# A change to a kernel

A Trainium2 kernel in raw Bass. Each change is traced through the code before it is run; then its result is given, and at the end why.

## The inputs

From the reference program:

~~~python
D_MODEL = 1024
BATCH = 1
SEQ = 256
DEPTH = 2
DEC_BATCH = 8
DEC_SEQ = 1
PAST_LEN = 2048
PAGE_SIZE = 128
D_A = D_MODEL // 2
D_B = D_MODEL // 2
CONV_A = 3
CONV_B = 31
D_IN = 3 * D_A + 2 * D_B
POOL_WINDOWS = (2, 4, 8, 16)
N_POOL = len(POOL_WINDOWS)
POOL_GROUP = D_MODEL // N_POOL
POOL_CTX = max(POOL_WINDOWS) - 1
D_FF = 2816
N_EXPERTS = 8
TOP_K = 2
D_FF_EXPERT = 3584
MOE_BLOCK = 128
N_EVEN = (DEPTH + 1) // 2
N_ODD = DEPTH // 2
EPS = 1e-6
kernel_name = "hybrid_conv_pool_moe_adaln_step"
_drawn_inputs = setup_inputs
def setup_inputs(seed: int = 0) -> dict:
    key = jax.random.key(seed)
    ks = jax.random.split(key, 32)
    f32 = jnp.float32
    nrm = lambda k, s, sc: jax.random.normal(k, s, f32) * sc
    D = D_MODEL
    return {
        "x_prompt": nrm(ks[0], (BATCH, SEQ, D), 1.0),
        "x_sample": nrm(ks[1], (DEC_BATCH, DEC_SEQ, D), 1.0),
        "state_a": nrm(ks[2], (N_EVEN, DEC_BATCH, CONV_A - 1, D_A), 1.0),
        "state_b": nrm(ks[3], (N_EVEN, DEC_BATCH, CONV_B - 1, D_B), 0.5),
        "state_c": nrm(ks[4], (N_ODD, DEC_BATCH, POOL_CTX, D), 1.0),
        "c_prompt": nrm(ks[5], (BATCH, D), 1.0),
        "c_sample": nrm(ks[6], (DEC_BATCH, D), 1.0),
        "w_ada": nrm(ks[7], (DEPTH, D, 6 * D), 0.5 * D ** -0.5),
        "b_ada": nrm(ks[8], (DEPTH, 6 * D), 0.02),
        "norm_mix": 1.0 + nrm(ks[9], (DEPTH, D), 0.02),
        "norm_ffn": 1.0 + nrm(ks[10], (DEPTH, D), 0.02),
        "norm_out": 1.0 + nrm(ks[11], (D,), 0.02),
        "w_in": nrm(ks[12], (N_EVEN, D, D_IN), D ** -0.5),
        "w_conv_a": nrm(ks[13], (N_EVEN, CONV_A, D_A), CONV_A ** -0.5),
        "w_conv_b": nrm(ks[14], (N_EVEN, CONV_B, D_B), CONV_B ** -0.5),
        "b_conv_b": nrm(ks[15], (N_EVEN, D_B), 0.02),
        "ln_b_g": 1.0 + nrm(ks[16], (N_EVEN, D_B), 0.02),
        "ln_b_b": nrm(ks[17], (N_EVEN, D_B), 0.02),
        "w_out": nrm(ks[18], (N_EVEN, D_A + D_B, D), (D_A + D_B) ** -0.5),
        "w_ffn_gate": nrm(ks[19], (N_EVEN, D, D_FF), D ** -0.5),
        "w_ffn_up": nrm(ks[20], (N_EVEN, D, D_FF), D ** -0.5),
        "w_ffn_down": nrm(ks[21], (N_EVEN, D_FF, D), D_FF ** -0.5),
        "w_pool": nrm(ks[22], (N_ODD, N_POOL, POOL_GROUP, POOL_GROUP), POOL_GROUP ** -0.5),
        "pool_scale": 1.0 + nrm(ks[23], (N_ODD, D), 0.1),
        "w_router": nrm(ks[24], (N_ODD, D, N_EXPERTS), D ** -0.5),
        "b_router": nrm(ks[25], (N_ODD, N_EXPERTS), 0.01),
        "w_exp_gate": nrm(ks[26], (N_ODD, N_EXPERTS, D, D_FF_EXPERT), D ** -0.5),
        "w_exp_up": nrm(ks[27], (N_ODD, N_EXPERTS, D, D_FF_EXPERT), D ** -0.5),
        "w_exp_down": nrm(ks[28], (N_ODD, N_EXPERTS, D_FF_EXPERT, D), D_FF_EXPERT ** -0.5),
    }
def setup_inputs(seed=0):
    import zlib
    import numpy as np
    out = dict(_drawn_inputs(seed))
    spreads = {}
    factors = {'norm_out': 22.027,
     'b_conv_b': 8.0,
     'ln_b_g': 24.739,
     'ln_b_b': 27.187,
     'norm_ffn': 5.357,
     'pool_scale': 9.843,
     'b_router': 8.0}
    for name, (base, spread) in spreads.items():
        noise = np.random.default_rng([zlib.crc32(name.encode()), seed]).standard_normal(out[name].shape)
        drawn = base * np.exp(spread * noise) if base else spread * noise
        out[name] = __import__('jax').numpy.asarray(drawn.astype(out[name].dtype))
    for name, factor in factors.items():
        out[name] = (out[name] * factor).astype(out[name].dtype)
    return out
~~~

## The kernel

This version passes the check below. Parts that the changes do not touch are left out, as marked.

~~~python
from contextlib import ExitStack
import concourse.bass as bass
from concourse import mybir
F32 = mybir.dt.float32
I32 = mybir.dt.int32
ALU = mybir.AluOpType
ACT = mybir.ActivationFunctionType
AX_X = mybir.AxisListType.X
P = 128
D = 1024
DT = D // P
NP = 256
NS = 8
NT = NP + NS
# ... lines 15 to 21 left out
FT = DFF // P
NE = 8
DFE = 3584
EPS = 1e-6
UNIT = 2048
RING = 14
# ... lines 28 to 36 stand in the diff
HALF_BLOCKS = 3 * D // BLK
def schedule():
    steps = [("ada", 0, b) for b in range(HALF_BLOCKS)]
    b = HALF_BLOCKS
    for i, blk in enumerate(IN_ORDER):
        steps.append(("in", blk))
        for _ in range(2 if i == len(IN_ORDER) - 1 else 1):
            steps.append(("ada", 0, b))
            b += 1
    steps += [("mid",), ("out", 0), ("out", 1), ("norm1",)]
    for i in range(FFN_STEPS):
# ... lines 48 to 53 stand in the diff
    units = []
    def block(w, c0, cols=BLK):
        rows = w.shape[0] // P
        for k0 in range(0, rows, 4):
            kn = min(4, rows - k0)
            units.append((w[k0 * P:(k0 + kn) * P, c0:c0 + cols].rearrange("(k p) n -> p k n", p=P), kn, cols))
    for step in schedule():
        if step[0] == "ada":
            block(w_ada[step[1]], step[2] * BLK)
        elif step[0] in ("in", "out", "down"):
            block({"in": w_in, "out": w_out, "down": w_down}[step[0]][0], step[1] * BLK)
        elif step[0] in ("gate", "up"):
            c0 = step[1] * BLK
# ... lines 67 to 72 stand in the diff
    u += [("state_b0", 2), ("state_b1", 3), ("state_a", 4), ("ssq0", 5)]
    turn = [0]
    def tiles(labels):
        for label in labels:
# ... lines 77 to 83 left out
        elif step[0] in ("out", "down"):
            tiles(f"{step[0]}{4 * step[1] + t}" for t in range(4))
        elif step[0] in ("gate", "up"):
# ... lines 87 to 99 left out
    seen, plan = [0] * 8, {}
    for label, b in u:
        seen[b] += 1
        plan[label] = (b, seen[b])
    return plan, seen
def build(nc, x_prompt, x_sample, state_a, state_b, state_c, c_prompt, c_sample, w_ada, b_ada, norm_mix,
          norm_ffn, norm_out, w_in, w_conv_a, w_conv_b, b_conv_b, ln_b_g, ln_b_b, w_out, w_ffn_gate,
          w_ffn_up, w_ffn_down, w_pool, pool_scale, w_router, b_router, w_exp_gate, w_exp_up, w_exp_down,
          y_prompt, y_sample, new_a_prompt, new_a_sample, new_b_prompt, new_b_sample, new_c_prompt,
# ... lines 109 to 115 stand in the diff
            return ctx.enter_context(nc.sbuf_tensor(name, shape, dt))
        def sem(name):
            return ctx.enter_context(nc.semaphore(name))
        bank = [ctx.enter_context(nc.psum_tensor(f"bank{b}", [P, 512], F32)) for b in range(8)]
        filled = [sem(f"bank{b}_filled") for b in range(8)]
# ... lines 121 to 126 stand in the diff
        BIG = sb("BIG", [P, FT * NT])
        MIX = sb("MIX", [P, 4224])
        xT = sb("xT", [P, DT, NT])
        def cut(region, at, *dims):
            n = 1
            for m in dims:
                n *= m
            v = region[:, at:at + n]
            if len(dims) == 2:
                return v.rearrange("p (a b) -> p a b", a=dims[0])
            if len(dims) == 3:
                return v.rearrange("p (a b c) -> p a b c", a=dims[0], b=dims[1])
            return v
# ... lines 140 to 164 left out
        sumB = cut(BIG, DT * (16 + NP), DT, 16 + NP)
        state_c_rows = cut(MIX, 0, D)
        st_c = cut(MIX, 1024, DT, NS, CTX)
        diff = cut(MIX, 2048, DT, NT)
# ... lines 169 to 185 stand in the diff
        ident = sb("ident", [P, P])
        ones = sb("ones", [P, P])
        before = sb("before", [P, P])
        tri = sb("tri", [P, NE, NE])
        valid = sb("valid", [P, 3, NE])
# ... lines 191 to 198 stand in the diff
        v_ffn = vec[:, 112:128].rearrange("p (l t) -> p l t", l=2)
        v_out = vec[:, 128:136]
# ... lines 201 to 223 left out
        pos_tab = sb("pos_tab", [P, 3, 2 * NE + 1])
        cnt = sb("cnt", [P, NE])
        flag_f = sb("flag_f", [P, 2 * NE + 2])
        flag = sb("flag", [P, 2 * NE + 2], I32)
        s = {}
        def on(name):
            if name not in s:
                s[name] = sem(name)
            return s[name]
# ... lines 233 to 238 left out
        def gate_of(n):
            part = (n % 2) * 3 + 2
            return mod[:, n // 2, part * DT:(part + 1) * DT, :]
        block = ctx.enter_context(nc.Block())
        @block.sync
        def _(sp):
            sp.wait_ge(on("c_loaded"), 2 * 16)
            sp.wait_ge(on("x_loaded"), 2 * 16)
            sp.wait_ge(on("vec_loaded"), 10 * 16)
# ... lines 248 to 281 stand in the diff
            chain = [0]
            def link(ins):
                chain[0] += 1
                ins.then_inc(on("pool_chain"), 1)
                pool.wait_ge(on("pool_chain"), chain[0])
# ... lines 287 to 295 left out
            g.affine_select(out=ident[:], in_=ident[:], compare_op=ALU.not_equal, fill=1.0, base=0,
                            pattern=[[-1, P]], channel_multiplier=1)
            g.affine_select(out=before[:], in_=before[:], compare_op=ALU.is_gt, fill=0.0, base=0,
# ... lines 299 to 307 stand in the diff
            link(g.tensor_tensor(pick_sum[:], ident[:, 0:NC], ident[:, 32:32 + NC], ALU.add))
            link(g.tensor_tensor(pick_sum[:], pick_sum[:], ident[:, 64:64 + NC], ALU.add))
            g.tensor_tensor(pick_sum[:], pick_sum[:], ident[:, 96:96 + NC], ALU.add).then_inc(on("consts_ready"), 1)
# ... lines 311 to 325 left out
            for k in range(KA):
                tap = v_conv_a[:, :, k:k + 1].to_broadcast([P, CT, NP])
                dst = a_x if k else a_c
# ... lines 329 to 335 left out
            pool.wait_ge(on("a_copied"), 3 * CT)
            g.tensor_tensor(mixed[:, 0:CT, :], a_b, a_c, ALU.mult).then_inc(on("ya_ready"), 1)
# ... lines 338 to 343 stand in the diff
            g.tensor_copy(slot_row, slot_row.bitcast(I32)).then_inc(on("slots_ready"), 1)
        @block.scalar
        def _(act):
            a = nc.scalar
            chain = [0]
            def link(ins):
                chain[0] += 1
                ins.then_inc(on("act_chain"), 1)
                act.wait_ge(on("act_chain"), chain[0])
            def wait_bank(label):
                b, n = plan[label]
                act.wait_ge(filled[b], n)
                return bank[b]
            def empty(label, ins):
                ins.then_inc(emptied[plan[label][0]], 1)
# ... lines 359 to 365 left out
            at = 0
# ... lines 367 to 461 left out
            for j in range(2):
                src = wait_bank(f"state_c{j}")[:, 0:480].rearrange("p (t b k) -> p (t b) k", t=4, b=NS)
                dst = st_c[:, 4 * j:4 * j + 4].rearrange("p t b k -> p (t b) k")
# ... lines 465 to 467 left out
            for i, (what, rows) in enumerate((("prompt", CTX), ("sample", NS))):
                for j in range(2):
                    label = f"new_c_{what}{j}"
                    b, n = plan[label]
                    empty(label, a.activation(new_c_rows[0:rows, i, j * 512:(j + 1) * 512],
                                              wait_bank(label)[0:rows, :], ACT.Copy))
                    act.wait_ge(emptied[b], n)
            act.dma_start(new_c_prompt[0, 0], new_c_rows[0:CTX, 0, :]).then_inc(on("new_stored"), 16)
            act.dma_start(new_c_sample[0, :, CTX - 1, :], new_c_rows[0:NS, 1, :]).then_inc(on("new_stored"), 16)
# ... lines 477 to 482 stand in the diff
                empty(label, a.activation(h_rows[0:n, t, 0:512], wait_bank(label)[0:n, :], ACT.Copy))
            landed("rows20")
            act.sem_inc(on("rows_even"), 1)
            act.wait_ge(on("centred_logits"), 1)
# ... lines 487 to 519 stand in the diff
                act.wait_ge(on("y_turned"), 2 * t + 1)
                a.activation(y_rows[0:n, t, 0:512], bank[2 * t][0:n, :], ACT.Copy).then_inc(on("y_copied_a"), 1)
                act.wait_ge(on("y_copied_a"), t + 1)
                act.wait_ge(on("y_copied_v"), t + 1)
                dst = y_sample[:, 0, :] if t == 2 else y_prompt[0, t * P:(t + 1) * P, :]
                act.dma_start(dst, y_rows[0:n, t, :]).then_inc(on("y_stored"), 16)
# ... lines 526 to 529 left out
        def _(dve):
            v = nc.vector
            chain = [0]
            def link(ins):
                chain[0] += 1
                ins.then_inc(on("dve_chain"), 1)
                dve.wait_ge(on("dve_chain"), chain[0])
# ... lines 537 to 544 left out
            dve.sem_inc(on("x_updated"), DT)
# ... lines 546 to 584 left out
            def residual(d, src, g):
                v.scalar_tensor_tensor(xT[:, d, 0:NP], src[:, 0:NP], g[:, d, 0:1], xT[:, d, 0:NP], ALU.mult, ALU.add)
                return v.tensor_tensor(tmp8[:, d, :], src[:, NP:NT], g[:, d, 1:NC], ALU.mult)
# ... lines 588 to 669 left out
            for i, w in enumerate(WINDOWS[:-1]):
                src, dst = bufs[i % 2], bufs[(i + 1) % 2]
                d0 = 2 * (i + 1)
                link(v.tensor_tensor(dst[:, d0:, 16:], src[:, d0:, 16:], src[:, d0:, 16 - w:16 - w + NP], ALU.add))
            for i, w in enumerate(WINDOWS):
# ... lines 675 to 686 left out
                v.scalar_tensor_tensor(out[:, :, NP:NT], tmp8[:, 2 * i:2 * i + 2, :], 1.0 / w, h[:, :, NP:NT],
                                       ALU.mult, ALU.subtract).then_inc(on("diff_ready"), 1)
# ... lines 689 to 696 left out
            empty("logits", v.tensor_tensor(lg[0:NS, 2, :], src[0:NS, 2 * NE:3 * NE], b_rt[0:NS, :], ALU.add))
            landed("logits")
# ... lines 699 to 704 stand in the diff
                empty(label, v.tensor_copy(h_rows[0:n, t, 512:1024], wait_bank(label)[0:n, :]))
# ... lines 706 to 734 left out
            link(v.tensor_scalar(flag_f[:, 2 * NE + 1:2 * NE + 2], stat[:, 0:1], float(WIDE), 1.0, ALU.is_gt, ALU.add))
            v.tensor_copy(flag[:], flag_f[:]).then_inc(on("flags_ready"), 1)
            dve.wait_ge(on("pm_ready"), 1)
            v.tensor_copy(pos_tab[:, :, 0:NE], pm[:, :, 0:NE])
# ... lines 739 to 753 stand in the diff
            landed("turned")
            dve.sem_inc(on("pmT_ready"), 1)
            for kind, dst in (("pos", posb), ("wgt", wgtb)):
                for e in range(NE):
                    label = f"{kind}{e}"
                    empty(label, v.tensor_copy(dst[:, e, :], wait_bank(label)[:, 0:NT]))
# ... lines 760 to 799 stand in the diff
            dve.sem_inc(on("x_ready"), 1)
            mean_square(4)
            for d in range(DT):
                v.scalar_tensor_tensor(hT[:, d, :], xT[:, d, :], v_out[:, d:d + 1], rstd[:], ALU.mult,
                                       ALU.mult).then_inc(on("y_ready"), 1)
            for t in range(3):
                n = TILES[t][1]
                dve.wait_ge(on("y_turned"), 2 * t + 2)
                v.tensor_copy(y_rows[0:n, t, 512:1024], bank[2 * t + 1][0:n, :]).then_inc(on("y_copied_v"), 1)
        @block.tensor
        def _(pe):
            t_ = nc.tensor
# ... lines 812 to 817 left out
            def fill(label, ins):
                ins.then_inc(filled[plan[label][0]], 1)
            def unit():
                n = next_unit[0]
# ... lines 822 to 828 stand in the diff
            def turn(out, in_, rows):
                return t_.transpose(out, in_, ident[0:rows, 0:rows])
# ... lines 831 to 869 left out
            def ada_turn():
                layer, blk = waiting.pop()
                bk, n = plan[f"acc{layer}_{blk}"]
                pe.wait_ge(emptied[bk], n)
                half = blk // HALF_BLOCKS
# ... lines 875 to 931 left out
            def hid0_ready(k0):
                for t in range(k0, min(k0 + 4, FT)):
                    bk, n = plan[f"up{t}"]
# ... lines 935 to 949 left out
            for step in schedule():
                kind = step[0]
# ... lines 952 to 988 left out
            for what, c0, n in (("prompt", NP - CTX, CTX), ("sample", NP, NS)):
                for j in range(2):
                    label = f"new_c_{what}{j}"
# ... lines 992 to 997 stand in the diff
            pe.wait_ge(on("h_ready"), 4 * DT)
# ... lines 999 to 1020 left out
            for r in range(3):
                ins = t_.matmul(b[:, 3 * NE:4 * NE], ones[:], mask[:, r, :], start=False, stop=(r == 2),
                                skip_group_check=True)
# ... lines 1024 to 1030 left out
            for kind, r0 in (("pos", 0), ("wgt", NE)):
                for e in range(NE):
                    label = f"{kind}{e}"
# ... lines 1034 to 1152 stand in the diff
            ins.then_inc(on("ssq_final"), 1)
            pe.wait_ge(on("y_ready"), DT)
            for t, (c0, n) in enumerate(TILES):
# ... lines 1156 to 1165 left out
def kernel(**inputs):
# ... lines 1167 to 1172 left out
    for name in _INS:
        a = _np.ascontiguousarray(inputs[name])
        arrays[f"in_{name}_dram"] = a
        args.append(nc.dram_tensor(f"in_{name}_dram", a.shape, _mybir.dt.from_np(a.dtype), kind="ExternalInput").ap())
    for i, shape in enumerate(_OUTS):
        args.append(nc.dram_tensor(f"out_{i}_dram", shape, _mybir.dt.float32, kind="ExternalOutput").ap())
# ... lines 1179 to 1181 left out
~~~

## The check

Each version is built for the chip and then run in the instruction-level simulator with its race detector on. The run must end, and the outputs must be finite and agree with the reference within bounds. A version can fail by a data race, a semaphore race, a deadlock, NaN or inf, wrong values, a read of memory that it has not written, or a refusal by the build. The simulator fills memory that was never written with NaN and refuses most reads of bytes that still belong to an earlier tile. The race detector takes semaphore waits and drains, with what follows from them, as order. Queue order serves between TensorE's matmuls and transposes, except in the row-tile case below; on another engine it does not order a compute instruction's write after an earlier compute instruction's read, whatever the distance. It also counts as data races, when nothing orders them, two engines on one PSUM bank and 32-partition quadrant, reads included; two matmuls from different row tiles of one tiling mode into one bank and quadrant; and two Pool instructions in which different Q7 cores both read or both write the same 16 partitions, the cores being counted from each operand's start partition. A wait on an engine's compute instruction covers its earlier compute instructions. Most reads of SBUF or PSUM bytes last written under another tensor's name are refused, padding included.

## Change 1, to the kernel above

~~~diff
--- before.py
+++ after.py
@@ -28,9 +28,15 @@
 BLK = 512
 KH = 2
 NARROW, WIDE = 96, 160
-PAIRS = DFE // (2 * P)
-CHUNKS = DFE // BLK
-EXPERT_UNITS = CHUNKS * 2 * KH + PAIRS
+GRP = 32
+QUAD = 4
+SPAN = DFE // QUAD
+SPLIT = ((0, 512), (512, 384))
+GMAX = WIDE // GRP
+DQ = D // QUAD
+DOWN_UNITS = DFE // (2 * P)
+EXPERT_LOADS = 4 * DT + DOWN_UNITS
+LOAD_SEMS = EXPERT_LOADS // 2
 TILES = ((0, P), (P, P), (NP, NS))
 IN_ORDER = (4, 3, 1, 2, 0)
 FFN_STEPS = -(-DFF // BLK)
@@ -48,6 +54,22 @@
         steps += [("gate", i), ("up", i), ("ada", 1, 2 * i), ("ada", 1, 2 * i + 1)]
     steps += [("state_c",), ("down", 0), ("down", 1)]
     return steps
+def expert_loads():
+    starts, at = [], 0
+    for kind in ("gate0", "up0", "gate1", "up1", "down"):
+        n = DOWN_UNITS if kind == "down" else DT
+        size = UNIT if kind == "down" else QUAD * SPLIT[int(kind[-1])][1]
+        for i in range(n):
+            starts.append((kind, i, at, size))
+            at += size
+    assert at % (RING * UNIT) == 0 and len(starts) == EXPERT_LOADS
+    return starts, at
+LOADS, EXPERT_SPAN = expert_loads()
+def loads_before(end):
+    at = end - RING * UNIT
+    if at > 0:
+        return sum(start < at for _, _, start, _ in LOADS)
+    return -sum(start - EXPERT_SPAN >= at for _, _, start, _ in LOADS)
 def ffn_tiles(i):
     return range(4 * i, min(4 * i + 4, FT))
 def weight_stream(w_ada, w_in, w_out, w_gate, w_up, w_down, w_pool):
@@ -67,6 +89,13 @@
             block((w_gate if step[0] == "gate" else w_up)[0], c0, min(BLK, DFF - c0))
     units.append((w_pool[0].rearrange("g (k p) n -> p (g k) n", p=P), 8, 256))
     return units
+GATE_BANKS = {3: (0, 1, 2), 5: (0, 1, 2, 3, 4)}
+UP_BANKS = (3, 4, 5)
+TURN_BANKS = {3: ((6, 7, 6), (0, 1, 2)), 5: ((5, 6, 7, 5, 6), (0, 1, 2, 3, 4))}
+OUT_BANKS = {3: (6, 7), 5: (5, 6, 7)}
+PLACE_BANKS = ((3, 4, 5, 6), (7, 3, 4, 5))
+def step_of(g, groups):
+    return 1 + GMAX - groups if g == groups - 1 else 1
 def bank_uses():
     u = [("cond", 0), ("params", 1)]
     u += [(f"x{d}", (2 + d) % 8) for d in range(DT)]
@@ -109,7 +138,7 @@
           new_c_sample):
     units = weight_stream(w_ada, w_in, w_out, w_ffn_gate, w_ffn_up, w_ffn_down, w_pool)
     UNITS0 = len(units)
-    assert EXPERT_UNITS % RING == 0
+    SLOT0 = -UNITS0 % RING
     plan, bank_total = bank_uses()
     with ExitStack() as ctx:
         def sb(name, shape, dt=F32):
@@ -121,6 +150,7 @@
         emptied = [sem(f"bank{b}_emptied") for b in range(8)]
         ring = sb("ring", [P, RING, UNIT])
         ring_loaded = [sem(f"ring{s}_loaded") for s in range(RING)]
+        expert_loaded = [sem(f"expert{s}_loaded") for s in range(LOAD_SEMS)]
         ring_used = sem("ring_used")
         ROWS = sb("ROWS", [P, 3072])
         HT = sb("HT", [P, DT * NT])
@@ -169,17 +199,16 @@
         new_c_rows = ROWS[:, 0:2 * D].rearrange("p (s n) -> p s n", s=2)
         h_rows = cut(ROWS, 0, 3, D)
         xg = cut(HT, 0, DT, WIDE)
-        hid = [cut(HT, DT * WIDE + b * 2 * WIDE, 2 * WIDE) for b in range(2)]
-        outT = cut(MIX, 0, DT, WIDE)
-        out_rows = cut(MIX, 1280, D)
-        out_rows_b = cut(MIX, 2304, D)
-        pick = cut(MIX, 3328, 3, WIDE)
-        slot_row = cut(MIX, 3808, WIDE)
+        pick = cut(HT, DT * WIDE, 3, WIDE)
+        sil = cut(MIX, 0, GMAX, 512)
+        out_rows = cut(MIX, 0, GMAX, DQ)
+        slot_row = cut(MIX, GMAX * 512, WIDE)
+        hid_t = sb("hid_t", [P, 3328])
+        hidT = ([cut(hid_t, g * 512, 512) for g in range(GMAX)],
+                [cut(hid_t, 2560 + g * 384, 384) if g < 2 else cut(MIX, 2720 + (g - 2) * 384, 384) for g in range(GMAX)])
         posb = cut(BIG, 0, NE, NT)
         wgtb = cut(BIG, NE * NT, NE, NT)
-        place = cut(BIG, 2 * NE * NT, NT)
-        place_b = cut(BIG, 2 * NE * NT + NT, NT)
-        sil = [cut(BIG, 2 * NE * NT + 2 * NT + b * 2 * WIDE, 2 * WIDE) for b in range(2)]
+        place = cut(BIG, 2 * NE * NT, GMAX, NT)
         beats = cut(BIG, 5392, 3, NE, NE)
         ties = cut(BIG, 5392 + 192, 3, NE, NE)
         y_rows = h_rows
@@ -191,8 +220,8 @@
         count_i = sb("count_i", [P, 16], I32)
         count = sb("count", [P, 16])
         share = sb("share", [P, 16])
-        slot_i = sb("slot_i", [P, 4], I32)
-        slot_col = sb("slot_col", [P, 2, 2])
+        slot_i = sb("slot_i", [P, 2 * GMAX], I32)
+        slot_col = sb("slot_col", [P, 2, GMAX])
         vec = sb("vec", [P, 292])
         bada = vec[:, 0:96].rearrange("p (l t) -> p l t", l=2)
         v_mix = vec[:, 96:112].rearrange("p (l t) -> p l t", l=2)
@@ -248,34 +277,30 @@
             for n, (src, kn, cols) in enumerate(units):
                 if n >= RING:
                     sp.wait_ge(ring_used, n - RING + 1)
-                dst = ring[:, n % RING, 0:kn * cols].rearrange("p (k n) -> p k n", k=kn)
+                dst = ring[:, (n + SLOT0) % RING, 0:kn * cols].rearrange("p (k n) -> p k n", k=kn)
                 sp.dma_start(dst, src).then_inc(ring_loaded[n % RING], 16)
+            gate_v = w_exp_gate[0].rearrange("e (k p) (j c) -> e k p j c", p=P, j=QUAD)
+            up_v = w_exp_up[0].rearrange("e (k p) (j c) -> e k p j c", p=P, j=QUAD)
+            down_v = w_exp_down[0].rearrange("e (h j i p) d -> e i h p j d", h=2, j=2, p=P)
+            ring_flat = ring[:].rearrange("p s n -> p (s n)")
             def expert_units(e, base):
-                n = 0
-                def load(src, k):
-                    nonlocal n
-                    sp.wait_ge(ring_used, base + (UNITS0 - RING + 1 + n))
-                    slot = (UNITS0 + n) % RING
-                    sp.dma_start(ring[:, slot, :].rearrange("p (k n) -> p k n", k=k), src).then_inc(ring_loaded[slot], 16)
-                    n += 1
-                gate_v = w_exp_gate[0].rearrange("e (h k p) f -> e h p k f", h=KH, p=P)
-                up_v = w_exp_up[0].rearrange("e (h k p) f -> e h p k f", h=KH, p=P)
-                down_v = w_exp_down[0].rearrange("e (q k p) d -> e q p k d", q=PAIRS, p=P)
-                for c in range(CHUNKS):
-                    for v in (gate_v, up_v):
-                        for h in range(KH):
-                            load(v[e, h, :, :, c * BLK:(c + 1) * BLK], 4)
-                    if c:
-                        load(down_v[e, 2 * c - 1], 2)
-                    load(down_v[e, 2 * c], 2)
-                load(down_v[e, PAIRS - 1], 2)
+                for n, (kind, i, start, size) in enumerate(LOADS):
+                    at = start % (RING * UNIT)
+                    if kind == "down":
+                        src, parts = down_v[e, i // 2, i % 2], 2
+                    else:
+                        c0, cols = SPLIT[int(kind[-1])]
+                        src, parts = (gate_v if kind[0] == "g" else up_v)[e, i, :, :, c0:c0 + cols], QUAD
+                    sp.wait_ge(ring_used, base + (UNITS0 + loads_before(start + size)))
+                    sp.dma_start(ring_flat[:, at:at + size].rearrange("p (k n) -> p k n", k=parts),
+                                 src).then_inc(expert_loaded[n % LOAD_SEMS], 16)
             with sp.Fori(0, NE) as e:
-                expert_units(e, e * EXPERT_UNITS)
+                expert_units(e, e * EXPERT_LOADS)
             sp.wait_ge(on("flags_ready"), 1)
             passes = sp.value_load(flag[0:1, 2 * NE + 1:2 * NE + 2], min_val=1, max_val=2)
             with sp.If(passes == 2):
                 with sp.Fori(0, NE) as e:
-                    expert_units(e, (e + NE) * EXPERT_UNITS)
+                    expert_units(e, (e + NE) * EXPERT_LOADS)
         @block.gpsimd
         def _(pool):
             g = nc.gpsimd
@@ -299,9 +324,10 @@
                             pattern=[[1, P]], channel_multiplier=-1)
             g.affine_select(out=tri[:], in_=tri[:], compare_op=ALU.is_gt, fill=0.0, base=0,
                             pattern=[[1, NE], [-1, NE]], channel_multiplier=0)
-            g.affine_select(out=valid[:, 2, :], in_=valid[:, 2, :], compare_op=ALU.is_gt, fill=0.0, base=NS,
-                            pattern=[[0, NE]], channel_multiplier=-1)
-            g.iota(slot_i[:], [[WIDE, 2], [P, 2]], base=0, channel_multiplier=1)
+            link(g.affine_select(out=valid[:, 2, :], in_=valid[:, 2, :], compare_op=ALU.is_gt, fill=0.0, base=NS,
+                                 pattern=[[0, NE]], channel_multiplier=-1))
+            for j in range(QUAD):
+                link(g.iota(slot_i[j * GRP:(j + 1) * GRP, :], [[WIDE, 2], [GRP, GMAX]], base=0, channel_multiplier=1))
             link(g.iota(count_i[:], [[1, 16]], base=1, channel_multiplier=0))
             g.tensor_copy(slot_col[:].rearrange("p a b -> p (a b)"), slot_i[:])
             g.tensor_copy(count[:], count_i[:])
@@ -338,6 +364,8 @@
             sample_mod(1)
             sample_mod(2)
             sample_mod(3)
+            pool.wait_ge(filled[plan["ssq3"][0]], plan["ssq3"][1])
+            g.memset(h_rows[:, 2, :], 0.0).then_inc(on("rows_cleared"), 1)
             pool.wait_ge(filled[plan["pool7"][0]], plan["pool7"][1])
             g.iota(slot_row.bitcast(I32), [[1, WIDE]], base=0, channel_multiplier=0).then_inc(on("slots_i"), 1)
             pool.wait_ge(on("slots_i"), 1)
@@ -477,6 +505,7 @@
             act.wait_ge(on("new_stored"), 6 * 16)
             squares(3)
             shifts(3)
+            act.wait_ge(on("rows_cleared"), 1)
             for t in range(3):
                 n = TILES[t][1]
                 label = f"rows{t}0"
@@ -487,33 +516,39 @@
             a.activation(pr[:], lg[:], ACT.Exp).then_inc(on("exp_ready"), 1)
             act.wait_ge(on("flags_ready"), 1)
             passes = act.value_load(flag[0:1, 2 * NE + 1:2 * NE + 2], min_val=1, max_val=2)
-            def expert_scalar(q, w):
-                for p in range(PAIRS):
-                    act.wait_ge(on("gate_done"), q * PAIRS + (p + 1))
-                    if p >= 2:
-                        act.wait_ge(on("hid_ready"), q * PAIRS + (p - 1))
-                    a.activation(sil[p % 2][:, 0:2 * w], bank[2 * (p % 2)][:, 0:2 * w],
-                                 ACT.Silu).then_inc(on("silu_ready"), 1)
+            def take_batch(q):
+                for b in range(3):
+                    n = min(3, DT - 3 * b)
+                    act.wait_ge(on("gathered"), q * 3 + (b + 1))
+                    a.activation(xg[:, 3 * b:3 * b + n, :], bank[b][:, 0:n * WIDE].rearrange("p (t n) -> p t n", t=n),
+                                 ACT.Copy).then_inc(on("xg_ready"), 1)
+            def expert_scalar(q, groups):
+                gate_banks = GATE_BANKS[groups]
+                for s, (_, cols) in enumerate(SPLIT):
+                    for g in range(groups):
+                        act.wait_ge(on("gate_done"), q * 2 * GMAX + (s * GMAX + g + 1))
+                        if s == 1:
+                            act.wait_ge(on("turned_hid"), q * 2 * GMAX + (g + 1))
+                        a.activation(sil[:, g, 0:cols], bank[gate_banks[g]][:, 0:cols],
+                                     ACT.Silu).then_inc(on("silu_ready"), step_of(g, groups))
                 act.wait_ge(on("out_done"), q + 1)
-                for b, d0, dn in ((4, 0, 3), (5, 3, 3), (6, 6, 2)):
-                    ins = a.activation(outT[:, d0:d0 + dn, 0:w],
-                                       bank[b][:, 0:dn * w].rearrange("p (t n) -> p t n", t=dn), ACT.Copy)
-                ins.then_inc(on("outT_ready"), 1)
-                act.wait_ge(on("turned_out"), q + 1)
-                m = min(w, P)
-                ins = a.activation(out_rows[0:m, 0:512], bank[7][0:m, :], ACT.Copy)
-                if w > P:
-                    a.activation(out_rows_b[0:w - P, 0:512], bank[5][0:w - P, :], ACT.Copy)
-                    a.activation(out_rows_b[0:w - P, 512:1024], bank[6][0:w - P, :], ACT.Copy)
-                a.activation(out_rows[0:m, 512:1024], bank[4][0:m, :], ACT.Copy).then_inc(on("out_rows_ready"), 1)
+                for i, b in enumerate(OUT_BANKS[groups]):
+                    if i == 1:
+                        continue
+                    n = min(2, groups - 2 * i)
+                    ins = a.activation(out_rows[:, 2 * i:2 * i + n, :],
+                                       bank[b][:, 0:n * DQ].rearrange("p (t n) -> p t n", t=n), ACT.Copy)
+                ins.then_inc(on("out_rows_ready"), 1)
+            take_batch(0)
             with act.Fori(0, passes) as ps:
                 with act.Fori(0, NE) as e:
                     q = ps * NE + e
                     wide = act.value_load(flag[0:1, bass.ds(q, 1)], min_val=0, max_val=1)
                     with act.If(wide == 1):
-                        expert_scalar(q, WIDE)
+                        expert_scalar(q, WIDE // GRP)
                     with act.Else():
-                        expert_scalar(q, NARROW)
+                        expert_scalar(q, NARROW // GRP)
+                    take_batch(q + 1)
             squares(4)
             for t in range(3):
                 n = TILES[t][1]
@@ -699,6 +734,7 @@
             wide3 = stat[:].unsqueeze(2).to_broadcast([P, 3, NE])
             link(v.tensor_reduce(stat[:], lg[:], AX_X, ALU.max))
             v.tensor_tensor(lg[:], lg[:], wide3, ALU.subtract).then_inc(on("centred_logits"), 1)
+            dve.wait_ge(on("rows_cleared"), 1)
             for t in range(3):
                 n = TILES[t][1]
                 label = f"rows{t}1"
@@ -739,15 +775,8 @@
             link(v.tensor_scalar(pos_tab[:, :, NE:2 * NE], pm[:, :, 0:NE], -float(WIDE), None, ALU.add))
             def pick_matrix(q):
                 for t in range(3):
-                    n = TILES[t][1]
-                    ins = v.tensor_scalar(pick[0:n, t, :], slot_row[0:n, :], pos_tab[0:n, t, bass.ds(q, 1)], None,
-                                          ALU.is_equal)
+                    ins = v.tensor_scalar(pick[:, t, :], slot_row, pos_tab[:, t, bass.ds(q, 1)], None, ALU.is_equal)
                 ins.then_inc(on("pick_ready"), 1)
-            def take_batch(q, w):
-                for b in range(4):
-                    dve.wait_ge(on("gathered"), q * 4 + (b + 1))
-                    v.tensor_copy(xg[:, 2 * b:2 * b + 2, 0:w],
-                                  bank[b][:, 0:2 * w].rearrange("p (t n) -> p t n", t=2)).then_inc(on("xg_ready"), 1)
             dve.wait_ge(on("slots_ready"), 1)
             pick_matrix(0)
             empty("turned", v.tensor_copy(pmT[:], wait_bank("turned")[0:2 * NE, 0:NT]))
@@ -760,40 +789,44 @@
             landed(f"wgt{NE - 1}")
             dve.wait_ge(on("flags_ready"), 1)
             passes = dve.value_load(flag[0:1, 2 * NE + 1:2 * NE + 2], min_val=1, max_val=2)
-            wide = dve.value_load(flag[0:1, 0:1], min_val=0, max_val=1)
-            with dve.If(wide == 1):
-                take_batch(0, WIDE)
-            with dve.Else():
-                take_batch(0, NARROW)
-            def expert_vector(q, w):
-                for p in range(PAIRS):
-                    dve.wait_ge(on("silu_ready"), q * PAIRS + (p + 1))
-                    dve.wait_ge(on("up_done"), q * PAIRS + (p + 1))
-                    v.tensor_tensor(hid[p % 2][:, 0:2 * w], bank[2 * (p % 2) + 1][:, 0:2 * w], sil[p % 2][:, 0:2 * w],
-                                    ALU.mult).then_inc(on("hid_ready"), 1)
+            def expert_vector(q, groups):
+                up_banks, turn_banks = GATE_BANKS[groups], TURN_BANKS[groups]
+                if groups * GRP == NARROW:
+                    up_banks = UP_BANKS
+                for s, (_, cols) in enumerate(SPLIT):
+                    for g in range(groups):
+                        dve.wait_ge(on("silu_ready"), q * 2 * GMAX + (s * GMAX + g + 1))
+                        dve.wait_ge(on("up_done"), q * 2 * GMAX + (s * GMAX + g + 1))
+                        v.tensor_tensor(sil[:, g, 0:cols], bank[up_banks[g]][:, 0:cols], sil[:, g, 0:cols],
+                                        ALU.mult).then_inc(on("hid_ready"), step_of(g, groups))
+                    for g in range(groups):
+                        dve.wait_ge(on("turned_hid"), q * 2 * GMAX + (s * GMAX + g + 1))
+                        v.tensor_copy(hidT[s][g], bank[turn_banks[s][g]][:, 0:cols]).then_inc(on("hidT_ready"),
+                                                                                             step_of(g, groups))
+                dve.wait_ge(on("out_done"), q + 1)
+                n = min(2, groups - 2)
+                v.tensor_copy(out_rows[:, 2:2 + n, :],
+                              bank[OUT_BANKS[groups][1]][:, 0:n * DQ].rearrange("p (t n) -> p t n", t=n)
+                              ).then_inc(on("out_rows_ready"), 1)
             with dve.Fori(0, passes) as ps:
                 with dve.Fori(0, NE) as e:
                     q = ps * NE + e
-                    for dst, half in ((place, 0), (place_b, 1)):
-                        m = P if half == 0 else WIDE - P
-                        v.scalar_tensor_tensor(dst[0:m, :], posb[0:m, bass.ds(e, 1), :].rearrange("p o n -> p (o n)"),
-                                               slot_col[0:m, bass.ds(ps, 1), half:half + 1].rearrange("p a b -> p (a b)"),
-                                               wgtb[0:m, bass.ds(e, 1), :].rearrange("p o n -> p (o n)"),
+                    for g in range(GMAX):
+                        v.scalar_tensor_tensor(place[:, g, :], posb[:, bass.ds(e, 1), :].rearrange("p o n -> p (o n)"),
+                                               slot_col[:, bass.ds(ps, 1), g:g + 1].rearrange("p a b -> p (a b)"),
+                                               wgtb[:, bass.ds(e, 1), :].rearrange("p o n -> p (o n)"),
                                                ALU.is_equal, ALU.mult).then_inc(on("place_ready"), 1)
+                    dve.wait_ge(on("gathered"), q * 3 + 3)
                     pick_matrix(q + 1)
                     wide = dve.value_load(flag[0:1, bass.ds(q, 1)], min_val=0, max_val=1)
                     with dve.If(wide == 1):
-                        expert_vector(q, WIDE)
+                        expert_vector(q, WIDE // GRP)
                     with dve.Else():
-                        expert_vector(q, NARROW)
-                    wide_next = dve.value_load(flag[0:1, bass.ds(q + 1, 1)], min_val=0, max_val=1)
-                    with dve.If(wide_next == 1):
-                        take_batch(q + 1, WIDE)
-                    with dve.Else():
-                        take_batch(q + 1, NARROW)
-                    for d in range(DT):
-                        dve.wait_ge(on("scattered"), q * DT + (d + 1))
-                        residual(d, bank[(7, 4, 5, 6)[d % 4]], gate_of(3)).then_inc(on("x_updated"), 1)
+                        expert_vector(q, NARROW // GRP)
+                    for h in range(2):
+                        for j in range(QUAD):
+                            dve.wait_ge(on("scattered"), q * DT + (h * QUAD + j + 1))
+                            residual(2 * j + h, bank[PLACE_BANKS[h][j]], gate_of(3)).then_inc(on("x_updated"), 1)
                     dve.wait_ge(on("x_updated"), q * DT + 2 * DT)
                     add_samples().then_inc(on("samples_added"), 1)
                     dve.wait_ge(on("samples_added"), q + 1)
@@ -822,7 +855,7 @@
                 next_unit[0] += 1
                 pe.wait_ge(ring_loaded[n % RING], 16 * (n // RING + 1))
                 src, kn, cols = units[n]
-                return ring[:, n % RING, 0:kn * cols].rearrange("p (k n) -> p k n", k=kn)
+                return ring[:, (n + SLOT0) % RING, 0:kn * cols].rearrange("p (k n) -> p k n", k=kn)
             def frees(ins):
                 if next_unit[0] > 1:
                     ins.then_inc(ring_used, 1)
@@ -992,6 +1025,8 @@
                     b = claim(label)
                     for t in range(4):
                         ins = t_.transpose(b[0:n, t * P:(t + 1) * P], hT[:, 4 * j + t, c0:c0 + n], ident[:])
+                        if label == "new_c_prompt0" and t == 0:
+                            ins.then_inc(ring_used, 1)
                     fill(label, ins)
             norm(3)
             pe.wait_ge(on("hs_ready"), 4)
@@ -1034,119 +1069,128 @@
                     b = claim(label)
                     fill(label, t_.matmul(b[:, 0:NT], ident[0:2 * NE, r0 + e:r0 + e + 1].to_broadcast([2 * NE, P]),
                                           pmT[:], start=True, stop=True))
-            def gather(q, w):
-                pe.wait_ge(on("pick_ready"), q + 1)
-                for b in range(4):
-                    for i in range(2):
-                        d = 2 * b + i
-                        for t, (_, n) in enumerate(TILES):
-                            ins = t_.matmul(bank[b][:, i * w:(i + 1) * w], h_rows[0:n, t, d * P:(d + 1) * P],
-                                            pick[0:n, t, 0:w], start=(i == 0 and t == 0), stop=(t == 2),
-                                            skip_group_check=True)
-                    ins.then_inc(on("gathered"), 1)
+            def gather(q, b, frees_last=False):
+                if b == 0:
+                    pe.wait_ge(on("pick_ready"), q + 1)
+                for i in range(min(3, DT - 3 * b)):
+                    d = 3 * b + i
+                    for t in range(3):
+                        ins = t_.matmul(bank[b][:, i * WIDE:(i + 1) * WIDE], h_rows[:, t, d * P:(d + 1) * P],
+                                        pick[:, t, :], start=(i == 0 and t == 0), stop=(t == 2), skip_group_check=True)
+                        if frees_last and i == 0 and t == 0:
+                            ins.then_inc(ring_used, 1)
+                ins.then_inc(on("gathered"), 1)
             pe.wait_ge(on("rows_even"), 1)
             for bk in range(8):
                 pe.wait_ge(emptied[bk], bank_total[bk])
+            for b in range(3):
+                gather(0, b)
             pe.wait_ge(on("flags_ready"), 1)
             passes = pe.value_load(flag[0:1, 2 * NE + 1:2 * NE + 2], min_val=1, max_val=2)
-            wide = pe.value_load(flag[0:1, 0:1], min_val=0, max_val=1)
-            with pe.If(wide == 1):
-                gather(0, WIDE)
-            with pe.Else():
-                gather(0, NARROW)
-            def expert_tensor(q, w):
-                cur = {}
-                n = [0]
-                def load(key, k):
-                    m = UNITS0 + n[0]
-                    n[0] += 1
-                    cur[key] = (m, ring[:, m % RING, :].rearrange("p (k n) -> p k n", k=k))
-                def loaded(key):
-                    m = cur[key][0]
-                    pe.wait_ge(ring_loaded[m % RING],
-                               q * (16 * EXPERT_UNITS // RING) + 16 * (m // RING + 1))
-                def down(p):
-                    pe.wait_ge(on("hid_ready"), q * PAIRS + (p + 1))
-                    if p == 0:
-                        pe.wait_ge(on("x_updated"), q * DT + DT)
-                    loaded(("down", p))
-                    wd = cur[("down", p)][1]
-                    for j in range(2):
-                        for d in range(DT):
-                            ins = t_.matmul(bank[4 + d // 3][:, (d % 3) * w:(d % 3 + 1) * w], wd[:, j, d * P:(d + 1) * P],
-                                            hid[p % 2][:, j * w:(j + 1) * w],
-                                            start=(p == 0 and j == 0 and d % 3 == 0), stop=(p == PAIRS - 1 and j == 1),
-                                            skip_group_check=True)
-                            if j == 0 and d == 0 and (p % 2 == 0 or p == PAIRS - 1):
-                                ins.then_inc(ring_used, 1 if p == PAIRS - 1 else 5 if p else 4)
-                    return ins
-                for p in range(PAIRS):
-                    c = p // 2
-                    if p % 2 == 0:
-                        for key in ("gate", "up"):
-                            for h in range(KH):
-                                load((key, c, h), 4)
-                        if c:
-                            load(("down", p - 1), 2)
-                        load(("down", p), 2)
-                    for key, bk in (("gate", 2 * (p % 2)), ("up", 2 * (p % 2) + 1)):
-                        if p == 0 and key == "gate":
-                            pe.wait_ge(on("xg_ready"), q * 4 + 4)
-                        if p >= 2:
-                            pe.wait_ge(on("silu_ready" if key == "gate" else "hid_ready"), q * PAIRS + (p - 1))
-                        if p % 2 == 0:
-                            loaded((key, c, 0))
-                            loaded((key, c, 1))
-                        for i in range(2):
-                            f = 2 * (p % 2) + i
-                            for k in range(DT):
-                                ins = t_.matmul(bank[bk][:, i * w:(i + 1) * w],
-                                                cur[(key, c, k // 4)][1][:, k % 4, f * P:(f + 1) * P], xg[:, k, 0:w],
-                                                start=(i == 0 and k == 0), stop=(k == DT - 1), skip_group_check=True)
-                                if p % 2 == 0 and key == "gate" and i == 0 and k == 0:
+            ring_flat = ring[:].rearrange("p s n -> p (s n)")
+            def expert_tensor(q, groups):
+                gate_banks, turn_banks = GATE_BANKS[groups], TURN_BANKS[groups]
+                up_banks = UP_BANKS if groups * GRP == NARROW else gate_banks
+                next_load = [0]
+                def load(parts):
+                    n = next_load[0]
+                    next_load[0] += 1
+                    _, _, start, size = LOADS[n]
+                    at = start % (RING * UNIT)
+                    pe.wait_ge(expert_loaded[n % LOAD_SEMS], q * 32 + 16 * (n // LOAD_SEMS + 1))
+                    return n, ring_flat[:, at:at + size].rearrange("p (k n) -> p k n", k=parts)
+                def turn_hid(s, g):
+                    pe.wait_ge(on("hid_ready"), q * 2 * GMAX + (s * GMAX + g + 1))
+                    b = bank[turn_banks[s][g]]
+                    if s == 0 and turn_banks[0].index(turn_banks[0][g]) < g:
+                        pe.wait_ge(on("hidT_ready"), q * 2 * GMAX + (turn_banks[0].index(turn_banks[0][g]) + 1))
+                    for i in range(SPLIT[s][1] // P):
+                        ins = t_.transpose(b[:, i * P:(i + 1) * P], sil[:, g, i * P:(i + 1) * P], ident[:])
+                    ins.then_inc(on("turned_hid"), step_of(g, groups))
+                def bank_free(kind, s, g):
+                    if (kind, s) == ("gate", 0):
+                        if g < 3:
+                            pe.wait_ge(on("xg_ready"), q * 3 + (g + 1))
+                        elif g == 3:
+                            pe.wait_ge(on("x_updated"), q * DT + DT)
+                    elif kind == "up" and groups * GRP != NARROW:
+                        pe.wait_ge(on("silu_ready"), q * 2 * GMAX + (s * GMAX + g + 1))
+                    elif (kind, s) == ("up", 0):
+                        if g == 0:
+                            pe.wait_ge(on("x_updated"), q * DT + DT)
+                    elif kind == "up":
+                        pe.wait_ge(on("hid_ready"), q * 2 * GMAX + (g + 1))
+                    elif groups * GRP != NARROW:
+                        pe.wait_ge(on("hid_ready"), q * 2 * GMAX + (g + 1))
+                    else:
+                        pe.wait_ge(on("silu_ready"), q * 2 * GMAX + (g + 1))
+                first_turns = len(set(turn_banks[0]))
+                for s, (_, cols) in enumerate(SPLIT):
+                    for kind, banks in (("gate", gate_banks), ("up", up_banks)):
+                        for k in range(DT):
+                            n, w = load(QUAD)
+                            for g in range(groups):
+                                if k == 0:
+                                    bank_free(kind, s, g)
+                                for j in range(QUAD):
+                                    ins = t_.matmul(bank[banks[g]][j * GRP:(j + 1) * GRP, 0:cols],
+                                                    xg[:, k, g * GRP:(g + 1) * GRP], w[:, j, :],
+                                                    start=(k == 0), stop=(k == DT - 1))
+                                    if n and g == 0 and j == 0:
+                                        ins.then_inc(ring_used, 1)
+                                if k == DT - 1:
+                                    ins.then_inc(on(f"{kind}_done"), step_of(g, groups))
+                            if (kind, s) == ("gate", 1) and k == 3:
+                                for g in range(first_turns):
+                                    turn_hid(0, g)
+                            if (kind, s) == ("gate", 1) and k == 4:
+                                for g in range(first_turns, groups):
+                                    turn_hid(0, g)
+                pe.wait_ge(on("hidT_ready"), q * 2 * GMAX + GMAX)
+                for u in range(DOWN_UNITS):
+                    if u == 4:
+                        for g in range(groups):
+                            turn_hid(1, g)
+                    i, s = u // 2, int(u >= 8)
+                    if u == 8:
+                        pe.wait_ge(on("hidT_ready"), q * 2 * GMAX + 2 * GMAX)
+                    n, w = load(2)
+                    for jj in range(2):
+                        c0 = (i - 4 * s) * P + (2 * (u % 2) + jj) * GRP
+                        for g in range(groups):
+                            b = bank[OUT_BANKS[groups][g // 2]]
+                            for j in range(QUAD):
+                                ins = t_.matmul(b[j * GRP:(j + 1) * GRP, (g % 2) * DQ:(g % 2 + 1) * DQ],
+                                                hidT[s][g][:, c0:c0 + GRP], w[:, jj, j * DQ:(j + 1) * DQ],
+                                                start=(u == 0 and jj == 0 and g % 2 == 0),
+                                                stop=(u == DOWN_UNITS - 1 and jj == 1), skip_group_check=True)
+                                if jj == 0 and g == 0 and j == 0:
                                     ins.then_inc(ring_used, 1)
-                        ins.then_inc(on(f"{key}_done"), 1)
-                    if p:
-                        down(p - 1)
-                load(("down", PAIRS - 1), 2)
-                down(PAIRS - 1).then_inc(on("out_done"), 1)
-            def combine(q, w):
-                m = min(w, P)
-                pe.wait_ge(on("outT_ready"), q + 1)
-                for d in range(DT):
-                    ins = t_.transpose(bank[7 if d < 4 else 4][0:m, (d % 4) * P:(d % 4 + 1) * P], outT[:, d, 0:m], ident[:])
-                if w > P:
-                    for d in range(DT):
-                        ins = t_.transpose(bank[5 + d // 4][0:w - P, (d % 4) * P:(d % 4 + 1) * P], outT[:, d, P:w], ident[:])
-                ins.then_inc(on("turned_out"), 1)
-                pe.wait_ge(on("place_ready"), 2 * q + 2)
-                pe.wait_ge(on("out_rows_ready"), q + 1)
-                for d in range(DT):
-                    if d >= 4:
-                        pe.wait_ge(on("x_updated"), q * DT + (DT + d - 3))
-                    b = bank[(7, 4, 5, 6)[d % 4]]
-                    ins = t_.matmul(b[:, 0:NT], out_rows[0:m, d * P:(d + 1) * P], place[0:m, :], start=True, stop=(w <= P))
-                    if w > P:
-                        ins = t_.matmul(b[:, 0:NT], out_rows_b[0:w - P, d * P:(d + 1) * P], place_b[0:w - P, :],
-                                        start=False, stop=True)
-                    ins.then_inc(on("scattered"), 1)
+                ins.then_inc(on("out_done"), 1)
+                gather(q + 1, 0, frees_last=True)
+                pe.wait_ge(on("place_ready"), q * GMAX + GMAX)
+                pe.wait_ge(on("out_rows_ready"), q * 2 + 2)
+                for h in range(2):
+                    for g in range(groups):
+                        for j in range(QUAD):
+                            if h and g == 0 and j:
+                                pe.wait_ge(on("x_updated"), q * DT + (DT + j))
+                            ins = t_.matmul(bank[PLACE_BANKS[h][j]][:, 0:NT],
+                                            out_rows[j * GRP:(j + 1) * GRP, g, h * P:(h + 1) * P],
+                                            place[j * GRP:(j + 1) * GRP, g, :], start=(g == 0), stop=(g == groups - 1))
+                            if g == groups - 1:
+                                ins.then_inc(on("scattered"), 1)
+                    if h == 0:
+                        gather(q + 1, 1)
+                        gather(q + 1, 2)
             with pe.Fori(0, passes) as ps:
                 with pe.Fori(0, NE) as e:
                     q = ps * NE + e
                     wide = pe.value_load(flag[0:1, bass.ds(q, 1)], min_val=0, max_val=1)
                     with pe.If(wide == 1):
-                        expert_tensor(q, WIDE)
+                        expert_tensor(q, WIDE // GRP)
                     with pe.Else():
-                        expert_tensor(q, NARROW)
-                    wide_next = pe.value_load(flag[0:1, bass.ds(q + 1, 1)], min_val=0, max_val=1)
-                    with pe.If(wide_next == 1):
-                        gather(q + 1, WIDE)
-                    with pe.Else():
-                        gather(q + 1, NARROW)
-                    with pe.If(wide == 1):
-                        combine(q, WIDE)
-                    with pe.Else():
-                        combine(q, NARROW)
+                        expert_tensor(q, NARROW // GRP)
             pe.wait_ge(on("sq_ready"), 5)
             for d in range(DT):
                 ins = t_.matmul(bank[0][:, 0:NT], ones[:], sq[:, d, :], start=(d == 0), stop=(d == DT - 1))
~~~

### Trace

1. Hunks in order.
- Constants: GRP 32, QUAD 4, SPAN 896, SPLIT (512, 384), 46 loads, 23 load semaphores.
- `expert_loads`, `loads_before`: the ring as a flat range of elements.
- Bank tables for 3 and 5 groups.
- `SLOT0` rotates the slots of the dense stream; `expert_loaded` is new.
- Regions: `pick` to HT, `sil`/`out_rows`/`slot_row` in MIX, new `hid_t`, five-group `place` in BIG.
- SP: new weight views and waits.
- Pool: four `iota` calls on 32 partitions, and a memset of `h_rows[:, 2, :]` signalling `rows_cleared`.
- ACT: takes over the xg copy; group-wise Silu; part of out_rows.
- DVE: full-height pick and place, `hidT` copies, residual order `2*j+h`.
- PE: extra `ring_used` increment at new_c_prompt0; gather, column-tiled gate/up/down, row-tiled scatter.

2. Ring geometry. gate0 and up0 are 16 loads of 2048 = 32768; gate1 and up1 are 16 of 1536 = 24576; down is 14 of 2048 = 28672. The sum 86016 is 3 × 28672. The first lap ends after load 13; the second holds 2 × 2048 + 16 × 1536 = 28672; the third is all down. No load straddles the end. `(UNITS0 + SLOT0) % RING` is 0, so the dense stream ends just before slot 0.

3. Is anything overwritten too early? Load 0 has at = 2048 - 28672 and 13 tail loads above it, so it waits for UNITS0 - 13 + base: slot 0's old unit. Load 13 waits for UNITS0 + base. Load 16 ends at 34304, at = 5632, three starts lie below, so loads 0, 1 and 2 are freed. PE increments once at each of loads 1..45 and once in `frees_last`: 46, matching `e * EXPERT_LOADS`. The last dense unit is freed at the first new_c transpose, after the pool matmuls. That replaces the removed increment at the first gate matmul. Load 13 of q+1 needs the gather increment, which PE reaches without that load. No cycle.

4. Can two loads on one semaphore be in flight? Load 23 requires 8 frees, so load 0 is consumed; load 45 requires 32, so load 22 is; next expert's load 0 requires 33 of the previous 46, covering load 23; its load 22 requires 8 of the new ones, covering old load 45. The wait `q * 32 + 16 * (n // LOAD_SEMS + 1)` therefore has one meaning.

5. Index algebra. Down rows are (2h+j)*896 + i*128 + p. PE uses i = u // 2 and quadrant 2*(u%2)+jj, column `(i - 4*s) * P + quadrant*32` of hidT. The transpose of sil, whose partitions are quadrant*32+slot, gives exactly that. u = 8 is i = 4, the first of the three blocks of s = 1. out_rows at partitions of j holds D columns j*256.., and half h is block 2j+h, as the residual uses.

6. Narrow banks. Gate 0,1,2 wait for `xg_ready` 1,2,3, all at k = 0, so k = 3..7 also see their batches. Up 3,4,5 wait for `x_updated` q*8+8. Turns 6,7,6: the third waits for hidT_ready 1. Gate of s=1 waits for silu, up of s=1 for hid. Turns of s=1 in 0,1,2 follow hid_ready, which itself follows silu_ready. Out 6,7 follow hidT_ready 5. Gather banks 0..2 follow hidT_ready 10. `step_of` gives the last group 3, so each half adds 5.

7. Wide banks. Gate and up share 0..4: up waits for silu, the next gate for hid. Group 3 waits for `x_updated` before bank 3. Turns 5,6,7,5,6 repeat after hidT_ready 1 and 2. Out 5,6,7 are emptied by ACT, DVE, ACT; PE needs `out_rows_ready` 2q+2, both increments.

8. Could row tiles collide in the scatter? h=0 puts j in banks 3,4,5,6; h=1 in 7,3,4,5. Bank 3 changes from row tile 0 to 1. The wait `x_updated` ≥ q*8+8+j for j = 1 follows the residual read of bank 3, which waited for its scatter. Banks 4 and 5 follow with j = 2 and 3. The gathers between use 1 and 2. Starts 0/32/64/96 are tile positions the Trainium skill (TensorE page) allows.

9. Accumulation flags. Down sets start only for even g in each quadrant; the odd group's columns have clear bits and overwrite. The Trainium skill's PSUM page says first_mm clears the bank in the written quadrants, so the four column tiles do not disturb one another. Gather similarly starts once per bank.

10. Full-height operands. Tile 2 of h_rows now contributes partitions 8..127. Pool zeros it, then ACT and DVE both wait for `rows_cleared` before their 8-row copies. The memset waits for ssq3; ACT ran squares(3) after `new_stored` 96, so earlier stores are finished. Zero rows make any finite pick value harmless. pos_tab's full columns 0..15 are written by printed full-partition operations. Column 16, used only at q+1 = 16, is set in lines left out.

11. Overlays. sil 0..2560, slot_row ..2720, hidT tail ..3872 of 4224. hid_t needs 2560+768 = 3328. out_rows overlaps sil, but is written after out_done, past the turns of sil; the next Silu follows the scatter through gate_done. pick ends at 1760 of 2112; DVE first writes it after rows21 and logits, and later after `gathered` 3q+3. place ends at 5544 and covers part of beats, whose routing use precedes flags_ready; some of those lines are left out. place is rewritten only after all eight `scattered` waits.

12. Pool. The valid select and each iota are linked, so the different core assignment of starts 32, 64 and 96 is separated. Each iota restarts at channel 0, giving slot g*32+r.

13. Ends of the loop. The last extra gather and ACT's xg copy precede squares(4), hence ssq_final, hence the hT writes. Bank 0 is free by sq_ready 5. The listed large SBUF buffers come to 197312 bytes with hid_t; smaller ones are partly unseen, and the total cannot be formed.

14. Forecast: no failing access was found. The riskiest new one is the reuse of banks 3..5 by another row tile, closed by `pe.wait_ge(on("x_updated"), q * DT + (DT + j))`. Remaining doubt is space, and checks on interleaved column-tile groups.

Verdict before the run: it passes the check (chance of passing: 80 in 100).

### Result

The version passed the check. It also gave the right result on a Trainium2 chip.

## Why change 1 passed

A near version failed with a data race:

~~~text
RaceCondition: Serialization hazard (Pool instruction with Q7 core 2 writing SBUF partitions 32-47 then Pool instruction with Q7 core 0 writing SBUF partitions 32-47): the earlier instruction is Pool instruction #18 and engine Pool is only synchronized with Pool instructions through #13 when the current instruction issues; two Q7 cores both reading, or both writing, the same 16 SBUF partitions at the same time can corrupt data and hang the Pool engine (seen on trn2 hardware). Make the Pool engine wait for the earlier instruction's completion before it issues the current one.
Earlier instruction:
[cut]
~~~

From that version to this one:

~~~diff
--- before.py
+++ after.py
@@ -325,8 +325,8 @@
             g.affine_select(out=tri[:], in_=tri[:], compare_op=ALU.is_gt, fill=0.0, base=0,
                             pattern=[[1, NE], [-1, NE]], channel_multiplier=0)
-            g.affine_select(out=valid[:, 2, :], in_=valid[:, 2, :], compare_op=ALU.is_gt, fill=0.0, base=NS,
-                            pattern=[[0, NE]], channel_multiplier=-1)
+            link(g.affine_select(out=valid[:, 2, :], in_=valid[:, 2, :], compare_op=ALU.is_gt, fill=0.0, base=NS,
+                                 pattern=[[0, NE]], channel_multiplier=-1))
             for j in range(QUAD):
-                g.iota(slot_i[j * GRP:(j + 1) * GRP, :], [[WIDE, 2], [GRP, GMAX]], base=0, channel_multiplier=1)
+                link(g.iota(slot_i[j * GRP:(j + 1) * GRP, :], [[WIDE, 2], [GRP, GMAX]], base=0, channel_multiplier=1))
             link(g.iota(count_i[:], [[1, 16]], base=1, channel_multiplier=0))
             g.tensor_copy(slot_col[:].rearrange("p a b -> p (a b)"), slot_i[:])
~~~

The place most easily broken is the switch in Pool from full-height operands to 32-partition ones. `affine_select` on `valid[:, 2, :]` starts at partition 0, so Q7 core 2 writes 32-47. The `iota` with j = 1 writes `slot_i[32:64, :]`; cores are counted from its start, so core 0 writes 32-47.

`link` raises `pool_chain` and makes Pool wait for it. A wait on an engine's compute instruction covers its earlier compute instructions, so `link(g.affine_select(...))` on `valid` orders every earlier full-height select before the four iotas. The near version lacked it. Its message gives the same cores and partitions: Pool instruction #18 writing with core 2, then a core 0 write, with Pool synchronized only through #13. It does not name the calls; #18 is likely the `valid` select and the later one the j = 1 iota.

The four iotas write disjoint partitions. The next clash is with `g.iota(count_i[:], ...)`, full height again, where core 2 would follow core 0 on 32-47. `link` around each iota closes it; the near version had this exposure too, but its message reports only the earlier pair.

That two cores on the same 16 partitions can corrupt data and hang Pool comes from the message, which calls it seen on trn2 hardware. This version also gave the right result on a chip.

The trace in hindsight. Step 12 closed the deciding place: linked `valid` select and iotas, with cores counted anew at starts 32, 64 and 96. It did not name the following full-height `count_i` iota, and step 14 ranked the bank 3..5 reuse as riskier; that access is closed too, by the `x_updated` wait. The recount agrees: 46 loads over 3 × 28672 elements, waits of 8, 32 and 33 frees, place ending at 5544, 197312 bytes.

Step 10 leans on left-out lines for column 16 of `pos_tab` and for `pm`, step 11 for the uses of `beats`, and step 13 could not form the space total. The build and run settle the doubts about space and interleaved column-tile groups for this version.

To carry over. When a Pool instruction is cut into pieces that start at partitions 32, 64 or 96, count the Q7 cores from each operand's start and check for a completion wait both between the preceding full-height instruction and the pieces and between the pieces and the next full-height one.
